# A change to a kernel

A Trainium2 kernel in raw Bass. Each change is traced through the code before it is run; then its result is given, and at the end why.

## The inputs

From the reference program:

~~~python
D_MODEL = 2048
BATCH = 1
SEQ = 256
DEPTH = 2
DEC_BATCH = 8
DEC_SEQ = 8
PAST_LEN = 256
PAGE_SIZE = 128
N_A_LAYERS = DEPTH // 2
N_B_LAYERS = DEPTH - N_A_LAYERS
POOL_WINDOWS = (2, 4, 8, 16)
N_POOL_GROUPS = len(POOL_WINDOWS)
POOL_GROUP_DIM = D_MODEL // N_POOL_GROUPS
POOL_BUF = max(POOL_WINDOWS) - 1
HEAD_DIM = 128
N_HEADS = D_MODEL // HEAD_DIM
N_KV_HEADS = 4
GQA_GROUP = N_HEADS // N_KV_HEADS
N_BRANCH = 3
CMP_BLOCK = 32
CMP_STRIDE = 16
CMP_HIDDEN = HEAD_DIM
SLC_BLOCK = 64
N_SELECT = 16
WINDOW = 512
WIN_QBLOCK = 128
SEL_QBLOCK = 16
N_BUCKETS = 32
MAX_DISTANCE = 128
D_FF = -(-8 * D_MODEL // (3 * 256)) * 256
RMS_EPS = 1e-6
SEL_BIG = 1e3
NEG_INF = -1e30
kernel_name = 'yoco_pool_nsa_decoder_step'
_drawn_inputs = setup_inputs
def setup_inputs(seed: int = 0) -> dict:
    key = jax.random.key(seed)
    ks = jax.random.split(key, 24)
    f32 = jnp.float32
    n_pages = PAST_LEN // PAGE_SIZE
    n_phys = -(-5 * DEC_BATCH * n_pages // 4)
    win_buf = min(WINDOW, PAST_LEN)
    qcols = N_HEADS * HEAD_DIM + N_BRANCH * N_HEADS
    kvcols = N_BRANCH * 2 * N_KV_HEADS * HEAD_DIM
    def nrm(k, shape, scale=1.0):
        return scale * jax.random.normal(k, shape, f32)
    perm = jax.random.permutation(ks[6], n_phys)
    page_table = perm[:DEC_BATCH * n_pages].reshape(DEC_BATCH, n_pages).astype(jnp.int32)
    return {
        'x_prompt': nrm(ks[0], (BATCH, SEQ, D_MODEL)),
        'x_sample': nrm(ks[1], (DEC_BATCH, DEC_SEQ, D_MODEL)),
        'state_pool': nrm(ks[2], (N_A_LAYERS, DEC_BATCH, POOL_BUF, D_MODEL)),
        'cache_cmp_kv': nrm(ks[3], (n_phys, PAGE_SIZE, 2, N_KV_HEADS, HEAD_DIM)),
        'cache_slc_kv': nrm(ks[4], (n_phys, PAGE_SIZE, 2, N_KV_HEADS, HEAD_DIM)),
        'state_win_kv': nrm(ks[5], (DEC_BATCH, win_buf, 2, N_KV_HEADS, HEAD_DIM)),
        'page_table': page_table,
        'norms': 1.0 + nrm(ks[7], (DEPTH, 4, D_MODEL), 0.05),
        'w_pool': nrm(ks[8], (N_A_LAYERS, N_POOL_GROUPS, POOL_GROUP_DIM, POOL_GROUP_DIM), POOL_GROUP_DIM ** -0.5),
        'pool_scale': 1.0 + nrm(ks[9], (N_A_LAYERS, D_MODEL), 0.1),
        'kv_norm': 1.0 + nrm(ks[10], (D_MODEL,), 0.05),
        'w_kv': nrm(ks[11], (D_MODEL, kvcols), D_MODEL ** -0.5),
        'cmp_pos': nrm(ks[12], (2, CMP_BLOCK, HEAD_DIM), 0.1),
        'cmp_w1': nrm(ks[13], (2, CMP_BLOCK, HEAD_DIM, CMP_HIDDEN), (CMP_BLOCK * HEAD_DIM) ** -0.5),
        'cmp_b1': nrm(ks[14], (2, CMP_HIDDEN), 0.01),
        'cmp_w2': nrm(ks[15], (2, CMP_HIDDEN, HEAD_DIM), CMP_HIDDEN ** -0.5),
        'w_q': nrm(ks[16], (N_B_LAYERS, D_MODEL, qcols), D_MODEL ** -0.5),
        'w_o': nrm(ks[17], (N_B_LAYERS, N_HEADS * HEAD_DIM, D_MODEL), (N_HEADS * HEAD_DIM) ** -0.5),
        'rel_bias': nrm(ks[18], (N_BUCKETS, N_HEADS), 0.2),
        'w_ffn_in': nrm(ks[19], (DEPTH, D_MODEL, 2 * D_FF), D_MODEL ** -0.5),
        'w_ffn_out': nrm(ks[20], (DEPTH, D_FF, D_MODEL), D_FF ** -0.5),
    }
def setup_inputs(seed=0):
    import zlib
    import numpy as np
    out = dict(_drawn_inputs(seed))
    spreads = {}
    factors = {'cmp_b1': 8.0}
    for name, (base, spread) in spreads.items():
        noise = np.random.default_rng([zlib.crc32(name.encode()), seed]).standard_normal(out[name].shape)
        drawn = base * np.exp(spread * noise) if base else spread * noise
        out[name] = __import__('jax').numpy.asarray(drawn.astype(out[name].dtype))
    for name, factor in factors.items():
        out[name] = (out[name] * factor).astype(out[name].dtype)
    return out
~~~

## The kernel

This version passes the check below. Parts that the changes do not touch are left out, as marked.

~~~python
from contextlib import ExitStack
import numpy as np
import concourse.bass as bass
from concourse import mybir
F32 = mybir.dt.float32
F32R = mybir.dt.float32r
I32 = mybir.dt.int32
ALU = mybir.AluOpType
ACT = mybir.ActivationFunctionType
AX = mybir.AxisListType
P = 128
D = 2048
KT = D // P
SEQ, DB, DS = 256, 8, 8
NS = DB * DS
NT = SEQ + NS
PAST = 256
PAGE = 128
NPG = PAST // PAGE
# ... lines 20 to 23 left out
BUF = 15
EXT_P = BUF + SEQ
EXT_B = BUF + DS
EXT = EXT_P + DB * EXT_B
NG = 4
GC = KT // NG
NH, NKV, HD = 16, 4, 128
# ... lines 31 to 33 left out
CB, CS = 32, 16
NCMP = (PAST - CB) // CS + 1
# ... lines 36 to 40 left out
NEW = NS
PW = KT * P
PO = HQ * P
P_POOL, P_FFN0 = 0, NG
# ... lines 45 to 47 left out
P_Q = P_KV + N_KVT
N_QT = NH + 1
P_WO = P_Q + N_QT
P_FFN1 = P_WO + KT
TOFF = KT - NG
C_ID, C_IM, C_HS, C_INV, C_RV = 0, 128, 192, 192 + 3 * 128, 192 + 3 * 128 + NG * NT
# ... lines 54 to 58 left out
    lo = (nc.sbuf_base + 31) // 32 * 32
# ... lines 60 to 65 left out
    def at(name, where, shape, dt=F32, off=None):
        n = int(np.prod(shape[1:])) * 4
        start = used.get(where, 0) if off is None else off
        used[where] = start + (n + 31) // 32 * 32
        return nc.alloc_sbuf_tensor_at(name, list(shape), dt, offset=region[where] + start)
    at.used = used
# ... lines 72 to 74 left out
NC4 = NKV * NCMP
SPANS_S = ((0, NC4), (64, SW_S), (64 + SW_S, SW_S))
def rep(ap, n):
    return ap.unsqueeze(1).broadcast_to([ap.shape[0], n, ap.shape[1]])
# ... lines 79 to 82 left out
def build(nc, x, st, gains, consts, onehot, rel, w_pool, w_in0, w_in1, w_out0, w_out1, w_kv, w_q, w_o, flips,
          cmp_data, cmp_w1, cmp_pos, cmp_b1, cmp_w2, slc_k, slc_kv, win_k, win_kv, pages,
          y_out, pool_p_out, pool_s_out, kv_out, win_out):
    at = plan_sbuf(nc)
# ... lines 87 to 91 left out
    ext = at("ext", "HID", [P, KT, EXT], off=0)
# ... lines 93 to 101 left out
    x_hi = at("x_hi", "X", [P, KT, NT], F32R)
    x_lo = at("x_lo", "X", [P, KT, NT], F32R)
    w_raw = at("w_raw", "RAW", [P, 2, PW])
    w_lo = at("w_lo", "LO", [P, 2, PW], F32R)
    w_hi = at("w_hi", "HI", [P, 2, PW], F32R)
    NP_ALL = DB * NPG
    rowsK = (at("rowsK0", "LO", [P, NP_ALL // 2, CS, 32], off=0), at("rowsK1", "RAW", [P, NP_ALL // 2, CS, 32], off=0))
    w1K = at("w1K", "Y", [P, CB, P], off=0)
# ... lines 110 to 112 left out
    w_rawX = at("w_rawX", "X", [P, PW], off=0)
    rowsV = at("rowsV", "HID", [P, NP_ALL, CS, 32], off=0)
    stS = at("stS", "X", [P, KT, DB, BUF], off=KT * NT * 4)
    w1V = at("w1V", "Z", [P, CB, P], off=0)
    sub1 = at("sub1", "Z", [P, DB * NKV, NSUB])
# ... lines 118 to 123 stand in the diff
    fold = at("fold", "X", [P, NSEQ], off=KT * NT * 4 + 2 * 2 * P * 4)
    rowsP = at("rowsP", "X", [P, 2, NKV * SEQ], off=KT * NT * 4 + (2 * 2 * P + NSEQ) * 4)
    vP = at("vP", "RAW", [P, 2, 2, NKV * HD], off=0)
    w_rawY = at("w_rawY", "Y", [P, PW], off=0)
    pastV = at("pastV", "LO", [P, 2, 2, NKV * HD], off=0)
# ... lines 129 to 134 left out
    cst = at("cst", "S", [P, C_INV])
    few = at("few", "S", [P, 8])
    rv, epsc, epsr, b1, b1e = few[:, 0:1], few[:, 1:2], few[:, 2:3], few[:, 3:5], few[:, 5:7]
    ones = at("ones", "S", [P, P])
# ... lines 139 to 141 left out
    acc = at("acc", "S", [P, NT], off=norm_at)
    r = at("r", "S", [P, NT])
    root = acc
    sq = at("sq", "S", [P, 2, NT])
# ... lines 146 to 153 left out
    hcS = at("hcS", "S", [P, 2, DB * NKV * NCMP])
    kcS = at("kcS", "S", [P, DB * NKV * NCMP])
    sub0 = at("sub0", "S", [P, DB * NKV, NSUB])
    hcP = at("hcP", "S", [P, 2, NKV * NCMP])
    tab = at("tab", "S", [NBUCK + 1, NH])
    shared_at = at.used["S"]
# ... lines 160 to 165 stand in the diff
    gT = at("gT", "S", [P, NT])
    gP = at("gP", "S", [P, 2, 3 * NH])
    vC = hcS[:, :, :].rearrange("p c n -> p (c n)")[:, 0:DB // 2 * HD].rearrange("p (n d) -> p n d", n=DB // 2)
    oN = at("oN", "S", [P, P])
    qS = at("qS", "S", [P, DB, NH, DS])
# ... lines 171 to 176 left out
    rootT, rT = rt[:, 0:3], rt[:, 3:6]
    ident = cst[:, C_ID:C_ID + P]
    row_dram = nc.dram_tensor("bias_by_distance", (NH, NL), F32, kind="Internal").ap()
    bias_dram = nc.dram_tensor("bias_rows", (NH, P, NL), F32, kind="Internal").ap()
    ps = nc.alloc_psum_tensor("ps", [P, 8, 512], F32)
    STAT = 7
    THIRDS = 0, P, NT - P
    def group_banks(c):
# ... lines 185 to 198 stand in the diff
    row_out = sem("row_out")
    bias_in, bias_s_in = sem("bias_in"), sem("bias_s_in")
    pastK_in, pastV_in = sem("pastK_in"), sem("pastV_in")
    states_out, rows_out, win_stored, y_stored = sem("states_out"), sem("rows_out"), sem("win_stored"), sem("y_stored")
# ... lines 203 to 209 stand in the diff
    yn_made, h_made, hacc_made, hg_made = sem("yn_made"), sem("h_made"), sem("hacc_made"), sem("hg_made")
    y_pool, y_dve = sem("y_pool"), sem("y_dve")
    xhi_made, x_made, x_used = sem("xhi_made"), sem("x_made"), sem("x_used")
# ... lines 213 to 219 stand in the diff
    rowsPV_made, rowsPK_made = sem("rowsPV_made"), sem("rowsPK_made")
    brow_sum, brow_made, b1_sum, b1_made = sem("brow_sum"), sem("brow_made"), sem("b1_sum"), sem("b1_made")
    hgx_made = sem("hgx_made")
    tab_made, trow_sum, trow_made, mask_set, bias_made = (
        sem(n) for n in ("tab_made", "trow_sum", "trow_made", "mask_set", "bias_made"))
    vt_sum, vt_made, vcp_made = sem("vt_sum"), sem("vt_made"), sem("vcp_made")
    vcs_sum, vcs_made = sem("vcs_sum"), sem("vcs_made")
    g_sum, sig_made, gates_made = sem("g_sum"), sem("sig_made"), sem("gates_made")
    s_made, s_read, max_made, exp_made, rec_made, p_made = (sem(n) for n in ("s_made", "s_read", "max_made",
                                                                             "exp_made", "rec_made", "p_made"))
    t_made, pTa_made, pTb_made, o_made, ohi_made, o_read = (sem(n) for n in ("t_made", "pTa_made", "pTb_made",
# ... lines 231 to 237 left out
    UNITS = NH + DB
    Q0, Q1 = CS, CS + P + CS
    ORDER = tuple(reversed(range(NG)))
# ... lines 241 to 250 left out
    def unit(p):
        b, k = divmod(p, 3)
        return NH + b if k == 1 else 2 * b + k // 2
    def place(u):
        return 3 * (u - NH) + 1 if u >= NH else 3 * (u // 2) + 2 * (u % 2)
    def c_rows(b):
        return slice(64 * (b % 2), 64 * (b % 2) + NC4)
    def is_sample(p):
        return 0 <= p < UNITS and unit(p) >= NH
    ext_s = ext[:, :, EXT_P:EXT].rearrange("p c (b j) -> p c b j", b=DB)
    KV_PARTS = (0, 3, 6, 8, 10, 12, 16, 20, 24)
# ... lines 262 to 269 left out
    def tiles_before(c, half):
        if isinstance(half, int):
            n = c + 2 * half
            return n * GC if n <= NG else n + TOFF
        return half * 2 + (c + TOFF)
    @block.sync
    def _(sp):
        def panel(c, half, src, width):
            slot = c % 2
# ... lines 279 to 287 left out
        def across(c, src, s):
            slot = (c + s) % 2
# ... lines 290 to 308 left out
        def page(p):
            return sp.value_load(pgs[0:1, p:p + 1], min_val=0, max_val=cmp_data.shape[1] - 1)
        sp.dma_start(pgs[:, :], pages[:, :]).then_inc(pages_in, 16)
        sp.dma_start(w1K[:, 0:CS, :], cmp_w1[0, :, 0:CS, :]).then_inc(w1K_in[0], 16)
        sp.wait_ge(pages_in, 16)
        half = NP_ALL // 2
        for p in range(half):
            if p == half // 2:
                sp.dma_start(w1K[:, CS:CB, :], cmp_w1[0, :, CS:CB, :]).then_inc(w1K_in[1], 16)
            sp.dma_start(rowsK[0][:, p, :, :], cmp_data[0, page(p)]).then_inc(cmpK_in[p // (half // 2)], 16)
# ... lines 319 to 334 stand in the diff
        sp.wait_ge(mix_made, NG)
        sp.dma_start(w1V[:, :, :], cmp_w1[1]).then_inc(w1V_in, 16)
        sp.wait_ge(mix_ready, NG)
# ... lines 338 to 392 left out
        for i in range(2, KT):
            panel(P_WO + i, 0, w_o[i], PW)
            if i < DB + 2:
                lo, hi = KV_PARTS[i - 2], KV_PARTS[i - 1]
# ... lines 397 to 408 left out
    def _(act):
        A = nc.scalar.activation
        def hi_split(c, half, width=PW, src=None):
            slot = c % 2
            src = w_raw[:, slot, 0:width] if src is None else src
            act.wait_ge(raw_in[slot], half * 16 + 16 * (c // 2 + 1))
            if not isinstance(half, int) or c + 2 * half >= 2:
                act.wait_ge(tile_made, tiles_before(c - 1, half))
            nc.scalar.copy(w_hi[:, slot, 0:width], src).then_inc(hi_made, 1)
        def tile_wait(c, half):
            act.wait_ge(tile_made, half * 2 + (c + TOFF + 1))
        def squares(m, src, ready, after=lambda i: None):
# ... lines 421 to 427 stand in the diff
            A(epsr[:, :], epsc[:, :], ACT.Sqrt)
        def rms_root(m):
            act.wait_ge(stat_made, m + 1)
            dst, src = (rootT, third_sum(m)[:, :, 0]) if m % 2 else (root[:, :], ps[:, STAT, 0:NT])
            A(dst, src, ACT.Sqrt, bias=epsc[:, 0:1], scale=1.0 / D).then_inc(root_made, 1)
# ... lines 433 to 440 left out
        def gelu(n, c, dst):
            act.wait_ge(cmp_pre, n + 1)
            act.wait_ge(b1_made, c + 1)
            A(dst.rearrange("p (a s) -> p a s", s=NCMP), sub0[:, 0:dst.shape[1] // NCMP, 0:NCMP],
              ACT.Gelu_apprx_tanh, bias=b1e[:, c:c + 1]).then_inc(cmp_hid, 1)
        def ffn(c, m, next_width, free=lambda: None, after=lambda: None):
# ... lines 447 to 489 left out
            def next_split(i):
                if i < KT - 2:
                    hi_split(o + i + 2, 0, PO)
                elif next_width and i == KT - 2:
# ... lines 494 to 501 stand in the diff
                x_high(k, g, i)
                A(y[:, i, :], h[:, i, :], ACT.Copy, scale=gn[:, g, i:i + 1]).then_inc(hg_made, 1)
                if i == 9:
                    hi_split(c + 2, 0)
                if i == 13:
                    hi_split(c + 3, 0)
            squares_pre(a, 0, 8)
            hi_split(c + 4, 0)
            squares_pre(a, 8, KT)
            hi_split(c + 5, 0)
            rms_root(m + 1)
# ... lines 513 to 518 stand in the diff
            for k in range(GC):
                i = ORDER[n] * GC + k
                dst = hg_front[:, (n - 1) * GC + k, :] if n else hg_back[:, k, :]
                A(dst, h[:, i, :], ACT.Copy, scale=gn[:, 0, i:i + 1]).then_inc(hgx_made, 1)
        def histories(lo, hi):
            nc.scalar.copy(ext_s[:, lo:hi, :, 0:BUF], stS[:, lo:hi, :, :]).then_inc(st_set, 1)
        for q in range(4):
            act.wait_ge(x_in[q], 16)
            nc.scalar.square(sq_all[:, q, :], h[:, q * GC:(q + 1) * GC, :].rearrange("p c t -> p (c t)")).then_inc(sqx_made, 1)
            if q == 3:
                act.dma_start(stS[:, :, :, :], st[:, :, :, :]).then_inc(st_in, 16)
# ... lines 530 to 536 stand in the diff
        def save_states(n):
            c = slice(ORDER[n] * GC, (ORDER[n] + 1) * GC)
            act.wait_ge(ext_made, n + 1)
            nc.scalar.copy(stP[:, c, :], ext[:, c, SEQ:EXT_P])
            nc.scalar.copy(stS[:, c, :, :], ext_s[:, c, :, DS:EXT_B]).then_inc(ext_saved, 1)
# ... lines 542 to 546 left out
        def feature(t):
            return ORDER[t // GC] * GC + t % GC
        def pool_tile(t):
# ... lines 550 to 561 stand in the diff
        act.wait_ge(st_set, 1)
        save_states(0)
# ... lines 564 to 566 left out
        act.wait_ge(st_set, 2)
        save_states(1)
# ... lines 569 to 575 stand in the diff
            pool_tile(t)
        act.wait_ge(lo_made, 2)
# ... lines 578 to 585 left out
        act.wait_ge(pages_in, 16)
        act.wait_ge(mix_ready, NG)
        act.wait_ge(states_out, 32)
        for t in range(2 * GC, 3 * GC):
            pool_tile(t)
# ... lines 591 to 603 stand in the diff
        act.wait_ge(vcs_sum, 1)
        for n in range(2):
            last = nc.scalar.copy(vC[c_rows(n), :, :], ps[c_rows(n), 5, :].rearrange("p (n d) -> p n d", d=HD))
# ... lines 607 to 654 left out
        def out_high(p):
            u, bank = unit(p), 6 + p % 2
# ... lines 657 to 663 left out
        def page(p):
            return act.value_load(pgs[0:1, p:p + 1], min_val=0, max_val=slc_kv.shape[0] - 1)
        def out_rows(p):
            act.wait_ge(o_made, p + 1)
            nc.scalar.copy(oN[:, :], ps[:, 6 + p % 2, 0:P]).then_inc(oN_made, 1)
            b = unit(p) - NH + 1
            if b < DB:
                act.wait_ge(o_made, place(NH + b - 1) + 1)
# ... lines 672 to 693 stand in the diff
        squares(5, y, lambda i: act.wait_ge(bank_read[(P_WO + i) % 2], (P_WO + i + TOFF) // 2 + 1),
                lambda i: hi_split(P_WO + i + 2, 0) if i < KT - 1 else None)
        post_and_pre(2, 5, 3, 6, P_FFN1)
# ... lines 697 to 699 left out
    def _(dve):
        V = nc.vector
        chain = [0]
        def link(ins):
            chain[0] += 1
            ins.then_inc(dve_chain, 1)
            dve.wait_ge(dve_chain, chain[0])
        def lo_split(c, half, width=PW, src=None):
            slot = c % 2
            src = w_raw[:, slot, 0:width] if src is None else src
            dve.wait_ge(hi_made, half * 2 + (c + 1))
            V.tensor_tensor(w_lo[:, slot, 0:width], src,
                            w_hi[:, slot, 0:width].bitcast(F32), ALU.subtract).then_inc(lo_made, 1)
        def tile_wait(c, half):
            dve.wait_ge(tile_made, half * 2 + (c + TOFF + 1))
        def rms_recip(m):
            dve.wait_ge(root_made, m + 1)
            if m % 2:
                V.reciprocal(rT, rootT).then_inc(r_made, 1)
                dve.wait_ge(rb_made, m // 2 + 1)
            else:
                V.reciprocal(r[:, :], root[:, :]).then_inc(r_made, 1)
                dve.wait_ge(r_made, m + 1)
        def x_low(k, g, i):
# ... lines 724 to 730 stand in the diff
            def add(i):
                dve.wait_ge(yn_made, 16 * a + i + 1)
# ... lines 733 to 738 stand in the diff
                    lo_split(c + 3, 0)
            rms_recip(m)
            for i in range(KT):
                if i > lag:
                    dve.wait_ge(h_made, KT * a + i - lag)
                V.scalar_tensor_tensor(out=t_add(i), in0=y[:, i, :], scalar=gn[:, g, i:i + 1],
                                       in1=r_post(c), op0=ALU.mult, op1=ALU.mult).then_inc(yn_made, 1)
                if i == 0 or i > lag:
                    add(max(i - lag, 0))
            if lag:
                add(KT - 1)
            for i in range(2, KT):
                if i == 8:
                    lo_split(c + 4, 0)
                dve.wait_ge(sq_made, 16 * m + i + 1)
                if i >= 4:
                    dve.wait_ge(hacc_made, (KT - 2) * a + i - 3)
                total = (acc, r)[i % 2][:, :]
                V.tensor_tensor(total, total, sq[:, i % 2, :], ALU.add).then_inc(hacc_made, 1)
            lo_split(c + 5, 0)
            rms_recip(m + 1)
        def last_norm(a, m, g):
# ... lines 761 to 763 left out
            def add(i):
# ... lines 765 to 784 left out
        link(V.tensor_tensor(sq_all[:, 1, :], sq_all[:, 0, :], sq_all[:, 3, :], ALU.add))
        link(V.tensor_tensor(sq_all[:, 3, 0:2 * NT], sq_all[:, 1, 0:2 * NT], sq_all[:, 1, 2 * NT:4 * NT], ALU.add))
        V.tensor_tensor(acc[:, :], sq_all[:, 3, 0:NT], sq_all[:, 3, NT:2 * NT], ALU.add).then_inc(x_sum, 1)
        def inputs(n):
# ... lines 789 to 796 stand in the diff
        def mix_low(n):
            g = ORDER[n]
# ... lines 799 to 804 left out
        def sample_means(n):
            g = ORDER[n]
            w = 2 ** (g + 1)
            src, bufs = ext_s[:, g * GC:(g + 1) * GC, :, :], (winA, winB)
# ... lines 809 to 813 left out
            for m in range(g + 1):
                d, dst = 2 ** m, bufs[m % 2][:, :, :].rearrange("p c (b j) -> p c b j", b=DB)
                lo = BUF - (w - 2 * d)
                link(V.tensor_tensor(dst[:, :, :, lo:EXT_B], src[:, :, :, lo:EXT_B], src[:, :, :, lo - d:EXT_B - d], ALU.add))
                src = dst
# ... lines 819 to 823 left out
        def prompt_means(n, between=lambda m: None):
# ... lines 825 to 827 left out
            bufs, lo = (postA, postB), BUF
# ... lines 829 to 835 left out
            for m in range(1, g + 1):
                d, src, dst = 2 ** m, bufs[1 - m % 2], bufs[m % 2]
# ... lines 838 to 844 left out
        def cmp_join(n, bank, nseq, pages_apart):
# ... lines 846 to 859 left out
            V.tensor_tensor(sub0[:, 0:nseq, 0:NCMP], sub0[:, 0:nseq, 0:NCMP], s1[:, 0:nseq, 1:NSUB],
                            ALU.add).then_inc(cmp_pre, 1)
        def bias_rows(c, bank):
            dve.wait_ge(brow_sum, c + 1)
            V.tensor_copy(brow[:, :], ps[:, bank, 0:P]).then_inc(brow_made, 1)
        def split_between(m):
# ... lines 866 to 896 stand in the diff
        dve.wait_ge(b1_sum, 1)
        bias_rows(1, 0)
# ... lines 899 to 907 stand in the diff
                n = pairs_before(c, q19, i)
                tile_wait(c, half)
                V.tensor_tensor(sg[:, :], ps[:, banks[0], 0:NT], r[:, :], ALU.mult).then_inc(bank_read[c % 2], 1)
# ... lines 911 to 965 left out
        def scaled(c, half, dst, bank=None):
# ... lines 967 to 1050 left out
        def scores_s(p):
            b, s3, a = unit(p) - NH, p % 3, 2 * (p % 2)
            W = PAST + NEW
# ... lines 1054 to 1080 left out
        def copy_p(p):
# ... lines 1082 to 1084 left out
            if is_sample(p):
                V.tensor_copy(pT[:, p % 2, 512:640], ps[:, 5, 0:P])
                rows = c_rows(unit(p) - NH)
# ... lines 1088 to 1091 left out
        def out_low(p):
            u, bank = unit(p), 6 + p % 2
# ... lines 1094 to 1125 left out
    def _(pool):
        G = nc.gpsimd
        def add_squares(m):
            pool.wait_ge(r_made, m)
# ... lines 1130 to 1136 stand in the diff
                pool.wait_ge(hg_made, KT * a + i + 1)
                pool.wait_ge(xhi_made, KT * k + i + 1)
                G.tensor_tensor(x_lo[:, i, :], y[:, i, :], x_hi[:, i, :].bitcast(F32), ALU.subtract).then_inc(x_made, 1)
        def clear_y(a, k):
            pool.wait_ge(x_made, KT * (k + 1))
            G.memset(y[:, :, :], 0.0).then_inc(y_zero, 1)
        def ffn(m):
# ... lines 1144 to 1148 left out
            with pool.Fori(0, NQ) as q:
# ... lines 1150 to 1152 left out
                pool.dma_start(win_out[b], win_kv[b, DS:PAST].rearrange("t c n -> t (c n)")).then_inc(win_stored, 16)
            a_pairs[0] += HT
            if m == 3:
                pool.wait_ge(cmp_pre, 2)
                pool.dma_start(oh[:, :], onehot[:, :]).then_inc(oh_in, 16)
            add_squares(m)
# ... lines 1159 to 1171 stand in the diff
        x_lows(1, 1)
        pool.wait_ge(trow_made, 1)
        pool.dma_start(row_dram[:, :], trow[:, 0:NL]).then_inc(row_out, 16)
        pool.wait_ge(row_out, 16)
        for n in range(NH // 2):
            pool.wait_ge(tile_made, P_KV + TOFF + 8 + 2 * n)
# ... lines 1178 to 1190 left out
        for p in range(UNITS):
# ... lines 1192 to 1201 left out
            else:
                W = PAST + NEW
# ... lines 1204 to 1216 left out
    def _(pe):
        M = nc.tensor.matmul
        T = nc.tensor.transpose
        def tile(c, half, kt, xh, xl, ready=None, used=None):
            slot = c % 2
            if half is None:
                pe.wait_ge(lo_made, c + 1)
            else:
                pe.wait_ge(lo_made, half * 2 + (c + 1))
                pe.wait_ge(bank_read[slot], half + (c + TOFF) // 2)
            out = ps[:, slot, 0:NT]
            for k in range(kt):
                if ready:
                    ready(k)
                wh, wl = w_hi[:, slot, k * P:(k + 1) * P], w_lo[:, slot, k * P:(k + 1) * P]
                M(out, wh, xh[:, k, :], start=(k == 0), stop=False)
                M(out, wh, xl[:, k, :], start=False, stop=False)
                last = M(out, wl, xh[:, k, :], start=False, stop=(k == kt - 1))
                if used and k < kt - 1:
                    last.then_inc(used, 1)
            last.then_inc(tile_made, 1)
# ... lines 1238 to 1240 left out
        def group(c, k):
            out = [ps[:, b, 0:NT] for b in group_banks(c)]
            for s in range(GC):
                slot = (c + s) % 2
# ... lines 1245 to 1258 left out
        def after_group(c, m, at_step=4, before=lambda: None):
            def sums(k):
                if k == at_step:
                    before()
                    pre_sum(m)
            tile(c + 4, None, KT, x_hi, x_lo, sums)
# ... lines 1265 to 1287 stand in the diff
            M(ps[:, STAT, 0:NT], ones[:, :], r[:, :], start=False, stop=True).then_inc(stat_made, 1)
        def x_ready(k):
            return lambda i: pe.wait_ge(x_made, 16 * k + i + 1)
# ... lines 1291 to 1311 left out
        def compress(bank, w1, rows, half, j):
            w = NP_ALL * 16
            return M(ps[:, bank + j // CS, half * w:(half + 1) * w], w1[:, j, :], rows[:, :, j % CS, :],
                     start=(j % CS == 0), stop=(j % CS == CS - 1))
# ... lines 1316 to 1321 left out
        def turn_bias(bank, c):
            pe.wait_ge(brow_made, c + 1)
            M(ps[:, bank, P:P + 1], brow[:, :], ones[:, 0:1], start=True, stop=True).then_inc(b1_sum, 1)
# ... lines 1325 to 1331 stand in the diff
        stay_warm(16)
        pe.wait_ge(w1K_in[0], 16)
        pe.wait_ge(cmpK_in[0], 16 * (NP_ALL // 4))
        keys(0, 0, CS)
        pe.wait_ge(w1K_in[1], 16)
        keys(0, CS, CB)
        pe.wait_ge(cmpK_in[1], 16 * (NP_ALL // 4))
# ... lines 1339 to 1352 stand in the diff
            pe.wait_ge(lo_made, s + 1)
            pe.wait_ge(mix_ready, s + 1)
# ... lines 1355 to 1366 left out
        pe.wait_ge(bank_read[0], KT // 2)
        pos_bias(0, 1, w1V)
        def values(half, lo, hi):
            n = NP_ALL // 2
            pe.wait_ge(cmpV_in[half], 16 * n)
# ... lines 1372 to 1387 stand in the diff
        across_rows(3, P_KV)
        pe.wait_ge(cmp_hid, 2)
        for b in range(DB):
            last = M(ps[c_rows(b), 5, b // 2 * HD:(b // 2 + 1) * HD], hcS[:, 1, b * NC4:(b + 1) * NC4], w2[:, 1, :],
# ... lines 1392 to 1411 left out
        def crow_part(c, w1, lo, hi):
            halves = w1[:, :, :].rearrange("p (a j) f -> p a j f", a=2)
            for j in range(lo, hi):
                for n in range(2):
                    o, q = n * NKV * SEQ // 2 + j, 64 * (j % 2) + 32 * n
                    rows = rowsP[:, c, o:o + NKV * SEQ // 2 - CS + 1:CS]
# ... lines 1418 to 1426 left out
        def turn_values(n):
            br, t = n // 2, n % 2
            for v in range(NKV):
                src = kv_tile((br + 1) * 2 * NKV + NKV + v)[:, t * P:(t + 1) * P]
# ... lines 1431 to 1444 left out
        for br in range(NBR):
# ... lines 1446 to 1462 left out
        def new_values():
            pe.wait_ge(vt_made, 2)
            for br in range(2):
                for v in range(NKV):
                    src = kv_tile((br + 1) * 2 * NKV + NKV + v)[:, SEQ:NT]
                    last = M(ps[br * NS:(br + 1) * NS, 5, v * HD:(v + 1) * HD], src, ident, start=True, stop=True)
            last.then_inc(vt_sum, 1)
        def kT(br, v):
            return kv_tile((br + 1) * 2 * NKV + v)
        def scores(p):
# ... lines 1473 to 1475 left out
            if u < NH:
# ... lines 1477 to 1481 left out
                M(ps[:, a + 1, Q1:Q1 + SEQ], q1, kT(1, v)[:, 0:SEQ], start=True, stop=True).then_inc(s_made, 1)
                return
            b = u - NH
            if b == 0:
                pe.wait_ge(qS_made, 1)
# ... lines 1487 to 1492 stand in the diff
                    M(ps[rows, a + br, 0:PAST], q, pastK[:, br, v, :], start=True, stop=True)
# ... lines 1494 to 1502 stand in the diff
                pe.wait_ge(pTa_made, p)
                pe.wait_ge(pTb_made, p)
            o = sc[:, p % 3, :]
            if not is_sample(p):
# ... lines 1507 to 1513 left out
            W = PAST + NEW
            for br in range(2):
                for t in range(2):
                    n = br * 2 + t
                    lo = 64 + br * (W + NEW) + t * P
# ... lines 1519 to 1524 left out
        def outputs(p):
            u, bank = unit(p), 6 + p % 2
            pe.wait_ge(pTa_made, p + 1)
            pe.wait_ge(pTb_made, p + 1)
            if p >= 2:
                pe.wait_ge(o_read, p - 1)
            t = pT[:, p % 2, :]
            if u < NH:
                v = slice((u // GQ) * HD, (u // GQ + 1) * HD)
                O = ps[:, bank, 0:SEQ]
                M(O, vP[:, 0, 0, v], t[:, 0:256], start=True, stop=False)
                M(O, vP[:, 1, 0, v], t[:, 256:512], start=False, stop=False)
                M(O, vCP[:, v], t[:, 768:1024], start=False, stop=False)
                M(O[:, P:SEQ], vP[:, 0, 1, v], t[:, 512:640], start=False, stop=False)
                M(O[:, P:SEQ], vP[:, 1, 1, v], t[:, 640:768], start=False, stop=True).then_inc(o_made, 1)
                return
            b = u - NH
            pe.wait_ge(pastV_in, 48 * (b + 1))
            if b == 0:
                pe.wait_ge(vcs_made, 1)
            def head(n):
                return slice(n * HD, (n + 1) * HD), ps[32 * n:32 * n + 32, bank, 0:HD]
            for br in range(2):
                for k in range(2):
                    for n in range(NKV):
                        v, O = head(n)
                        c0 = (br * 2 + k) * P + 32 * n
                        M(O, t[:, c0:c0 + 32], pastV[:, br, k, v], start=(br == 0 and k == 0), stop=False)
            for n in range(NKV):
                v, O = head(n)
                M(O, t[:, 512 + 32 * n:544 + 32 * n], vN[:, v], start=False, stop=False)
            M(ps[:, bank, 0:HD], t[c_rows(b), 768:896], vC[c_rows(b), b // 2, :], start=False, stop=True).then_inc(o_made, 1)
        def turn_outputs(p):
            pe.wait_ge(oN_made, unit(p) - NH + 1)
            T(ps[:, 6 + p % 2, P:2 * P], oN[:, :], ident).then_inc(oN_sum, 1)
        for s in range(UNITS + 4):
# ... lines 1561 to 1564 left out
            if s == 1:
                new_values()
# ... lines 1567 to 1580 stand in the diff
        stay_warm(1)
        across_rows(5, P_FFN1)
# ... lines 1583 to 1601 left out
    for br in range(NBR):
# ... lines 1603 to 1630 left out
    consts, hot, flip = shape_constants()
# ... lines 1632 to 1675 left out
~~~

## The check

Each version is built for the chip and then run in the instruction-level simulator with its race detector on. The run must end, and the outputs must be finite and agree with the reference within bounds. A version can fail by a data race, a semaphore race, a deadlock, NaN or inf, wrong values, a read of memory that it has not written, or a refusal by the build. The simulator fills memory that was never written with NaN and refuses most reads of bytes that still belong to an earlier tile.

## Change 1, to the kernel above

~~~diff
--- before.py
+++ after.py
@@ -118,6 +118,7 @@
     brow = at("brow", "Z", [P, P])
     winA = at("winA", "Z", [P, GC, DB * EXT_B], off=0)
     winB = at("winB", "Z", [P, GC, DB * EXT_B])
+    sq_wide = at("sq_wide", "X", [P, 2 * KT * NT], off=0)
     w1Kp = at("w1Kp", "RAW", [P, CB, P], off=0)
     w1Vp = at("w1Vp", "Z", [P, CB, P], off=0)
     crow = at("crow", "X", [P, 2, 2 * P], off=KT * NT * 4)
@@ -160,6 +161,7 @@
     postA = at("postA", "S", [P, GC, BUF + SEQ])
     postB = at("postB", "S", [P, GC, BUF + SEQ])
     inv = at("inv", "S", [P, NG, CS])
+    w_rawS = at("w_rawS", "S", [P, PW], off=shared_at)
     at.used["S"] = shared_at
     vCP = at("vCP", "S", [P, NKV * HD])
     biasC = at("biasC", "S", [P, 2, NH, NCMP])
@@ -185,14 +187,18 @@
         return 1 - c % 2, 2, 3, 4
     def third_sum(m):
         return ps[:, STAT - 2:STAT + 1, 0:1] if m > 1 else ps[:, STAT, 0:3].unsqueeze(2)
+    rx = ps[:, 5, 0:NT]
+    def sq_group(n):
+        lo = (KT + ORDER[n] * GC) * NT
+        return sq_wide[:, lo:lo + GC * NT].rearrange("p (c t) -> p c t", c=GC)
     def r_post(c):
         return ps[:, c % 2, 0:NT]
     sem = nc.alloc_semaphore
     x_in, const_in, st_in = [sem("x_in%d" % n) for n in range(4)], sem("const_in"), sem("st_in")
     cmp_half = sem("cmp_half")
     inv_in, w1K_in, sqx_made, x_sum = sem("inv_in"), [sem("w1K_in0"), sem("w1K_in1")], sem("sqx_made"), sem("x_sum")
-    gain_in, pos_in = sem("gain_in"), sem("pos_in")
-    pages_in, cmpK_in = sem("pages_in"), [sem("cmpK_in0"), sem("cmpK_in1"), sem("cmpK_in2")]
+    gain_in, pos_in, ident_in = sem("gain_in"), sem("pos_in"), sem("ident_in")
+    pages_in, cmpK_in = sem("pages_in"), [sem("cmpK_in%d" % n) for n in range(4)]
     w1V_in, cmpV_in = sem("w1V_in"), [sem("cmpV_in0"), sem("cmpV_in1")]
     raw_in = [sem("raw_in0"), sem("raw_in1")]
     w1Vp_in, w1Kp_in, oh_in, trow_out = sem("w1Vp_in"), sem("w1Kp_in"), sem("oh_in"), sem("trow_out")
@@ -203,7 +209,7 @@
     hi_made, lo_made, tile_made = sem("hi_made"), sem("lo_made"), sem("tile_made")
     bank_read = [sem("bank_read0"), sem("bank_read1")]
     hid_hi_made, hid_made, y_zero = sem("hid_hi_made"), sem("hid_made"), sem("y_zero")
-    set_made, acc_made = sem("set_made"), sem("acc_made")
+    set_made, acc_made, acc_sum_made = sem("set_made"), sem("acc_made"), sem("acc_sum_made")
     sq_made, stat_made, root_made, r_made = (sem(n) for n in ("sq_made", "stat_made",
                                                                        "root_made", "r_made"))
     rb_made = sem("rb_made")
@@ -213,7 +219,7 @@
     silu_made, sgr_made = sem("silu_made"), sem("sgr_made")
     st_set, ext_made, ext_saved = sem("st_set"), sem("ext_made"), sem("ext_saved")
     mix_made, mixhi_made, mix_ready = sem("mix_made"), sem("mixhi_made"), sem("mix_ready")
-    inputs_made, pooled = sem("inputs_made"), sem("pooled")
+    pooled, pad_set, rx_made = sem("pooled"), sem("pad_set"), sem("rx_made")
     cmp_sum, cmp_pre, cmp_hid, kc_sum, kc_made = (sem(n) for n in ("cmp_sum", "cmp_pre", "cmp_hid", "kc_sum",
                                                                    "kc_made"))
     crow_sum, crow_made, fold_made = sem("crow_sum"), sem("crow_made"), sem("fold_made")
@@ -319,16 +325,16 @@
         for i in range(4):
             sp.dma_start(h[:, i * GC:(i + 1) * GC, :], x[:, i * GC:(i + 1) * GC, :]).then_inc(x_in[i], 16)
         for p in range(half):
-            sp.dma_start(rowsK[1][:, p, :, :], cmp_data[0, page(half + p)]).then_inc(cmpK_in[2], 16)
+            sp.dma_start(rowsK[1][:, p, :, :], cmp_data[0, page(half + p)]).then_inc(cmpK_in[2 + p // (half // 2)], 16)
+        sp.dma_start(w_rawS[:, :], w_pool[ORDER[1]]).then_inc(raw_in[1], 16)
         sp.wait_ge(stat_made, 1)
         sp.dma_start(w_rawX[:, :], w_pool[ORDER[0]]).then_inc(raw_in[0], 16)
-        sp.dma_start(cst[:, :], consts[:, 0:C_INV]).then_inc(const_in, 16)
         sp.dma_start(rv[:, :], consts[:, C_RV:C_RV + 1], allow_slow_non_contiguous=True).then_inc(const_in, 16)
         sp.dma_start(b1[:, :], cmp_b1[:, :]).then_inc(const_in, 16)
         sp.dma_start(w2[:, :, :], cmp_w2[:, :, :]).then_inc(const_in, 16)
         sp.dma_start(tab[0:NBUCK, :], rel[:, :]).then_inc(const_in, 16)
         sp.wait_ge(lo_made, 1)
-        sp.dma_start(w_rawX[:, :], w_pool[ORDER[1]]).then_inc(raw_in[1], 16)
+        sp.dma_start(w_rawX[:, :], w_pool[1]).then_inc(raw_in[1], 16)
         sp.wait_ge(cmp_sum, 1)
         panel(2, 0, w_pool[ORDER[2]], PW)
         panel(3, 0, w_pool[ORDER[3]], PW)
@@ -421,7 +427,7 @@
             for i in range(KT):
                 ready(i)
                 if i >= 2:
-                    act.wait_ge(acc_made, KT * (m // 2) + i)
+                    act.wait_ge(acc_made, KT * (m // 2 - 1) + i)
                 nc.scalar.square(sq[:, i % 2, :], src[:, i, :]).then_inc(sq_made, 1)
                 after(i)
         def sqrt_table():
@@ -494,8 +500,12 @@
                     hi_split(o + i + 2, 0, next_width)
             sqrt_table()
             squares(m, y, lambda i: act.wait_ge(bank_read[(o + i) % 2], (o + i + TOFF) // 2 + 1), next_split)
-        def post_and_pre(a, m, k, g, c):
+        def first_hidden():
+            gelu(0, 0, hcS[:, 0, :])
+            sqrt_table()
+        def post_and_pre(a, m, k, g, c, behind_root=lambda: None):
             rms_root(m)
+            behind_root()
             hi_split(c + 1, 0)
             for i in range(KT):
                 act.wait_ge(h_made, KT * a + i + 1)
@@ -513,6 +523,7 @@
         act.dma_start(gn[:, :, :], gains[:, :, :]).then_inc(gain_in, 16)
         act.dma_start(inv[:, :, :], consts[:, C_INV:C_RV].rearrange("p (g t) -> p g t", g=NG)[:, :, 0:CS]).then_inc(inv_in, 16)
         act.dma_start(pos[:, :, :], cmp_pos[:, :, :]).then_inc(pos_in, 16)
+        act.dma_start(cst[:, :], consts[:, 0:C_INV]).then_inc(ident_in, 16)
         act.wait_ge(set_made, 1)
         sqrt_table()
         def gained(n):
@@ -530,7 +541,8 @@
         act.wait_ge(gain_in, 16)
         gained(0)
         gained(1)
-        rms_root(0)
+        act.wait_ge(stat_made, 1)
+        A(rootT, ps[:, STAT, 0:3], ACT.Sqrt, bias=epsc[:, 0:1], scale=1.0 / D).then_inc(root_made, 1)
         gained(2)
         act.wait_ge(st_in, 16)
         histories(3 * GC, KT)
@@ -550,12 +562,12 @@
             act.wait_ge(tile_made, t + 1)
             n = feature(t)
             A(y[:, n, :], ps[:, t % 2, 0:NT], ACT.Copy, scale=gn[:, G_POOL, n:n + 1]).then_inc(bank_read[t % 2], 1)
-        def square_y(t):
-            act.wait_ge(pooled, t // GC + 1)
-            act.wait_ge(bank_read[t % 2], t // 2 + 1)
-            if t >= 2:
-                act.wait_ge(acc_made, t)
-            nc.scalar.square(sq[:, t % 2, :], y[:, feature(t), :]).then_inc(sq_made, 1)
+        def squares_y(n):
+            act.wait_ge(pooled, n + 1)
+            for b_ in range(2):
+                act.wait_ge(bank_read[b_], (n + 1) * GC // 2)
+            c = slice(ORDER[n] * GC, (ORDER[n] + 1) * GC)
+            nc.scalar.square(sq_group(n), y[:, c, :]).then_inc(sq_made, GC)
         def past_values(p):
             at_page = act.value_load(pgs[0:1, p:p + 1], min_val=0, max_val=cmp_data.shape[1] - 1)
             act.dma_start(rowsV[:, p, :, :], cmp_data[1, at_page]).then_inc(cmpV_in[0], 16)
@@ -569,7 +581,7 @@
         save_states(2)
         hi_split(0, 0, src=w_rawX[:, :])
         save_states(3)
-        hi_split(1, 0, src=w_rawX[:, :])
+        hi_split(1, 0, src=w_rawS[:, :])
         pool_tile(0)
         mix_high(1)
         for t in range(1, GC):
@@ -591,13 +603,12 @@
             past_values(2 * (t - 2 * GC) + 1)
         for n in range(GC):
             pool_tile(3 * GC + n)
-            square_y(n)
-        for t in range(GC, KT):
-            square_y(t)
+            if n == 1:
+                squares_y(0)
+        for n in range(1, NG):
+            squares_y(n)
         hi_split(P_FFN0, 0)
-        gelu(0, 0, hcS[:, 0, :])
-        sqrt_table()
-        post_and_pre(0, 1, 0, 2, P_FFN0)
+        post_and_pre(0, 1, 0, 2, P_FFN0, first_hidden)
         ffn(P_FFN0, 3, PW, after=lambda: gelu(1, 1, hcS[:, 1, :]))
         post_and_pre(1, 3, 1, G_KV, P_KV)
         hi_split(P_KV + 6, 0)
@@ -672,22 +683,32 @@
                 for n in range(NPG):
                     act.dma_start(pastV[:, 0, n, :], slc_kv[page(b * NPG + n), :, 1, :]).then_inc(pastV_in, 16)
                 act.dma_start(pastV[:, 1, :, :], win_kv[b, :, 1, :].rearrange("(t p) n -> p t n", p=P)).then_inc(pastV_in, 16)
+        def hi_half(n):
+            slot, part = P_WO % 2, slice(n * PW // 2, (n + 1) * PW // 2)
+            if n == 0:
+                act.wait_ge(raw_in[slot], 16 * (P_WO // 2 + 1))
+                act.wait_ge(tile_made, tiles_before(P_WO - 1, 0))
+                act.wait_ge(s_read, place(NH // 2 - 1) + 1)
+            last = nc.scalar.copy(w_hi[:, slot, part], w_raw[:, slot, part])
+            if n:
+                last.then_inc(hi_made, 1)
         for s in range(UNITS + 4):
             if s >= 4:
                 out_high(s - 4)
+            if s == UNITS + 1:
+                out_rows(s - 3)
             if 2 <= s < UNITS + 2:
                 copy_p(s - 2)
             if s < UNITS:
                 exps(s)
+            if s in (UNITS - 3, UNITS - 2):
+                hi_half(s - (UNITS - 3))
             if s == 0:
                 act.wait_ge(vt_sum, 5)
                 nc.scalar.copy(vN[:, :], ps[:, 5, :]).then_inc(vt_made, 1)
-            if is_sample(s - 3):
+            if s <= UNITS and is_sample(s - 3):
                 out_rows(s - 3)
-            if s == UNITS:
-                act.wait_ge(s_read, place(NH // 2 - 1) + 1)
-                hi_split(P_WO, 0)
-            if s == UNITS + 1:
+            if s == UNITS + 2:
                 act.wait_ge(s_read, UNITS)
                 hi_split(P_WO + 1, 0, src=w_rawY[:, :])
         sqrt_table()
@@ -724,7 +745,7 @@
             dve.wait_ge(xhi_made, 16 * k + i + 1)
             V.scalar_tensor_tensor(out=x_lo[:, i, :], in0=h[:, i, :], scalar=gn[:, g, i:i + 1],
                                    in1=x_hi[:, i, :].bitcast(F32), op0=ALU.mult, op1=ALU.subtract).then_inc(x_made, 1)
-        def post_norm(a, m, g, c):
+        def post_norm(a, m, g, c, at_seven=lambda: None):
             lag = 0 if c == P_FFN0 else 1
             def t_add(i):
                 return ps[:, STAT - i % 2 * lag, 0:NT]
@@ -733,6 +754,8 @@
                 V.tensor_tensor(h[:, i, :], h[:, i, :], t_add(i), ALU.add).then_inc(h_made, 1)
                 if i == 2:
                     lo_split(c + 1, 0)
+                if i == 7:
+                    at_seven()
                 if i == 11:
                     lo_split(c + 2, 0)
                 if i == 15:
@@ -789,8 +812,8 @@
             c = slice(ORDER[n] * GC, (ORDER[n] + 1) * GC)
             src = hg_front[:, (n - 1) * GC:n * GC, :] if n else hg_back
             dve.wait_ge(hgx_made, (n + 1) * GC)
-            V.tensor_tensor(ext[:, c, BUF:EXT_P], src[:, :, 0:SEQ], rep(r[:, 0:SEQ], GC), ALU.mult)
-            rs = rep(r[:, SEQ:NT], GC).rearrange("p c (b j) -> p c b j", b=DB)
+            V.tensor_tensor(ext[:, c, BUF:EXT_P], src[:, :, 0:SEQ], rep(rx[:, 0:SEQ], GC), ALU.mult)
+            rs = rep(rx[:, SEQ:NT], GC).rearrange("p c (b j) -> p c b j", b=DB)
             V.tensor_tensor(ext_s[:, c, :, BUF:EXT_B], src[:, :, SEQ:NT].rearrange("p c (b j) -> p c b j", b=DB), rs,
                             ALU.mult).then_inc(ext_made, 1)
             dve.wait_ge(ext_made, n + 1)
@@ -866,31 +889,43 @@
             if m == 0:
                 lo_split(3, 0)
         bias_rows(0, 4)
-        rms_recip(0)
+        dve.wait_ge(root_made, 1)
+        V.reciprocal(rT, rootT).then_inc(r_made, 1)
+        dve.wait_ge(rx_made, 1)
         inputs(0)
         sample_means(0)
         inputs(1)
         inputs(2)
         mix_low(0)
-        inputs(3)
         dve.wait_ge(cmp_half, 1)
         lo_split(0, 0, src=w_rawX[:, :])
+        inputs(3)
         sample_means(1)
         mix_low(1)
-        lo_split(1, 0, src=w_rawX[:, :])
+        lo_split(1, 0, src=w_rawS[:, :])
         sample_means(2)
         mix_low(2)
         sample_means(3)
         lo_split(2, 0)
         mix_low(3)
+        dve.wait_ge(pad_set, 1)
         prompt_means(0, split_between)
         for n in range(1, NG):
             prompt_means(n)
+        dve.wait_ge(sq_made, 2 * GC)
+        link(V.tensor_tensor(sq_group(1), sq_group(0), sq_group(1), ALU.add))
+        dve.wait_ge(sq_made, 3 * GC)
+        link(V.tensor_tensor(sq_group(2), sq_group(1), sq_group(2), ALU.add))
+        dve.wait_ge(sq_made, 4 * GC)
+        link(V.tensor_tensor(sq_group(3), sq_group(2), sq_group(3), ALU.add))
+        two = sq_group(3)
+        link(V.tensor_tensor(two[:, 0:2, :], two[:, 0:2, :], two[:, 2:4, :], ALU.add))
+        V.tensor_tensor(acc[:, :], two[:, 0, :], two[:, 1, :], ALU.add).then_inc(acc_sum_made, 1)
         def hidden_bias(c, col):
             dve.wait_ge(b1_sum, c + 1)
             V.scalar_tensor_tensor(out=b1e[:, c:c + 1], in0=col, scalar=1.0 / 32, in1=b1[:, c:c + 1], op0=ALU.mult,
                                    op1=ALU.add).then_inc(b1_made, 1)
-        dve.wait_ge(const_in, 16 * 5)
+        dve.wait_ge(const_in, 16 * 4)
         hidden_bias(0, ps[:, 4, P:P + 1])
         cmp_join(0, 2, DB * NKV, True)
         dve.wait_ge(brow_made, 1)
@@ -899,9 +934,10 @@
         lo_split(P_FFN0, 0)
         hidden_bias(1, ps[:, 0, P:P + 1])
         dve.wait_ge(b1_made, 2)
-        dve.wait_ge(kc_sum, 1)
-        V.tensor_copy(kcS[:, :], ps[:, 2, 0:DB * NKV * NCMP]).then_inc(kc_made, 1)
-        post_norm(0, 1, 1, P_FFN0)
+        def copy_kcS():
+            dve.wait_ge(kc_sum, 1)
+            V.tensor_copy(kcS[:, :], ps[:, 2, 0:DB * NKV * NCMP]).then_inc(kc_made, 1)
+        post_norm(0, 1, 1, P_FFN0, copy_kcS)
         def ffn(c, next_width, after=lambda: None):
             def pair(q19, i, w, banks=(c % 2, (c + 1) % 2), first=True, second=True):
                 half = q19 + i
@@ -1130,7 +1166,7 @@
             G.memset(acc[:, :], 0.0).then_inc(acc_made, 1)
             for i in range(KT - 1):
                 pool.wait_ge(sq_made, 16 * (m - 1) + i + 1)
-                pool.wait_ge(acc_made, KT * (m // 2) + i + 1)
+                pool.wait_ge(acc_made, KT * (m // 2 - 1) + i + 1)
                 G.tensor_tensor(acc[:, :], acc[:, :], sq[:, i % 2, :], ALU.add).then_inc(acc_made, 1)
         def x_lows(a, k):
             for i in range(KT):
@@ -1159,13 +1195,13 @@
         a_pairs = [0]
         G.memset(epsc[:, :], EPS).then_inc(hid_made, 1)
         G.memset(ones[:, :], 1.0)
-        G.memset(postA[:, :, 0:BUF], 0.0)
-        G.memset(postB[:, :, 0:BUF], 0.0)
         G.memset(ext[:, :, 0:BUF], 0.0).then_inc(set_made, 1)
         pool.wait_ge(ext_saved, NG)
         pool.dma_start(pool_p_out[:, :, :], stP[:, :, :]).then_inc(states_out, 16)
         pool.dma_start(pool_s_out[:, :, :, :], stS[:, :, :, :]).then_inc(states_out, 16)
-        add_squares(1)
+        pool.wait_ge(lo_made, 2)
+        G.memset(postA[:, :, 0:BUF], 0.0)
+        G.memset(postB[:, :, 0:BUF], 0.0).then_inc(pad_set, 1)
         x_lows(0, 0)
         clear_y(0, 0)
         ffn(3)
@@ -1265,23 +1301,23 @@
             pe.wait_ge(bank_read[c % 2], (c + 4 + TOFF) // 2 - 1)
             tile(c + 5, None, KT, x_hi, x_lo)
         def acc_sum(m):
-            pe.wait_ge(acc_made, KT * (m // 2 + 1))
-            for n, t in enumerate(THIRDS if m > 1 else ()):
+            pe.wait_ge(acc_made, KT * (m // 2))
+            for n, t in enumerate(THIRDS):
                 M(third_sum(m)[:, n], acc[:, t:t + P], ones[:, 0:1], start=True, stop=False)
             pe.wait_ge(sq_made, KT * m)
             for n, t in enumerate(THIRDS):
-                if m == 1:
-                    M(third_sum(m)[:, n], acc[:, t:t + P], ones[:, 0:1], start=True, stop=False)
                 last = M(third_sum(m)[:, n], sq[:, (KT - 1) % 2, t:t + P], ones[:, 0:1], start=False, stop=True)
             last.then_inc(stat_made, 1)
+        def spread_root(bank):
+            done = 0
+            for n, t in enumerate(THIRDS):
+                last = M(ps[:, bank, done:t + P], rT[:, n:n + 1].broadcast_to([P, P]), ident[:, done - t:P],
+                         start=True, stop=True)
+                done = t + P
+            return last
         def across_rows(m, c):
             pe.wait_ge(r_made, m + 1)
-            done = 0
-            for n, t in enumerate(THIRDS):
-                last = M(ps[:, c % 2, done:t + P], rT[:, n:n + 1].broadcast_to([P, P]), ident[:, done - t:P],
-                         start=True, stop=True)
-                done = t + P
-            last.then_inc(rb_made, 1)
+            spread_root(c % 2).then_inc(rb_made, 1)
         def pre_sum(m):
             pe.wait_ge(hacc_made, (KT - 2) * (m // 2))
             M(ps[:, STAT, 0:NT], ones[:, :], acc[:, :], start=True, stop=False)
@@ -1325,7 +1361,8 @@
         def keys(q, lo, hi):
             w, n = NP_ALL * 8, NP_ALL // 4
             for j in range(lo, hi):
-                last = M(ps[:, 2 + j // CS, q * w:(q + 1) * w], w1K[:, j, :], rowsK[0][:, q * n:(q + 1) * n, j % CS, :],
+                last = M(ps[:, 2 + j // CS, q * w:(q + 1) * w], w1K[:, j, :],
+                         rowsK[q // 2][:, (q % 2) * n:(q % 2 + 1) * n, j % CS, :],
                          start=(j % CS == 0), stop=(j % CS == CS - 1))
             return last
         pe.wait_ge(set_made, 1)
@@ -1339,14 +1376,20 @@
         keys(1, 0, CS)
         pe.wait_ge(pos_in, 16)
         pos_bias(4, 0, w1K)
-        keys(1, CS, CS + 4)
+        keys(1, CS, CB).then_inc(cmp_half, 1)
+        pe.wait_ge(cmpK_in[2], 16 * (NP_ALL // 4))
+        keys(2, 0, 4)
         pe.wait_ge(x_sum, 1)
-        M(ps[:, STAT, 0:NT], ones[:, :], acc[:, :], start=True, stop=True).then_inc(stat_made, 1)
-        keys(1, CS + 4, CB).then_inc(cmp_half, 1)
-        pe.wait_ge(cmpK_in[2], 16 * (NP_ALL // 2))
-        for j in range(CB):
-            last = compress(2, w1K, rowsK[1], 1, j)
-        last.then_inc(cmp_sum, 1)
+        for n, t in enumerate(THIRDS):
+            last = M(ps[:, STAT, n:n + 1], acc[:, t:t + P], ones[:, 0:1], start=True, stop=True)
+        last.then_inc(stat_made, 1)
+        keys(2, 4, 8)
+        pe.wait_ge(r_made, 1)
+        pe.wait_ge(ident_in, 16)
+        spread_root(5).then_inc(rx_made, 1)
+        keys(2, 8, CB)
+        pe.wait_ge(cmpK_in[3], 16 * (NP_ALL // 4))
+        keys(3, 0, CB).then_inc(cmp_sum, 1)
         turn_bias(4, 0)
         for s in range(NG):
             g = ORDER[s]
@@ -1372,16 +1415,21 @@
             for j in range(lo, hi):
                 last = compress(5, w1V, rowsV[:, half * n:(half + 1) * n, :, :], half, j)
             return last
-        values(0, 0, 24)
+        values(0, 0, 30)
         turn_bias(0, 1)
-        acc_sum(1)
-        values(0, 24, CB)
+        pe.wait_ge(acc_sum_made, 1)
+        for n, t in enumerate(THIRDS):
+            last = M(third_sum(1)[:, n], acc[:, t:t + P], ones[:, 0:1], start=True, stop=True)
+        last.then_inc(stat_made, 1)
+        values(0, 30, CB)
+        values(1, 0, 2)
+        pe.wait_ge(b1_made, 2)
+        across_rows(1, P_FFN0)
+        values(1, 2, 12)
         pe.wait_ge(cmp_hid, 1)
         M(ps[:, 2, 0:DB * NKV * NCMP], w2[:, 0, :], hcS[:, 0, :], start=True, stop=True).then_inc(kc_sum, 1)
-        values(1, 0, 4)
-        pe.wait_ge(b1_made, 2)
-        across_rows(1, P_FFN0)
-        values(1, 4, CB).then_inc(cmp_sum, 1)
+        values(1, 12, CB).then_inc(cmp_sum, 1)
+        pe.wait_ge(kc_made, 1)
         ffn(P_FFN0, 0, 2, 0)
         acc_sum(3)
         stay_warm(1)
@@ -1487,6 +1535,8 @@
             pe.wait_ge(pastK_in, 48 * (b + 1))
             def stacked(v):
                 return qS[:, b, v * GQ:(v + 1) * GQ, :].rearrange("p h i -> p (h i)"), slice(32 * v, 32 * v + 32)
+            M(ps[:, a, PAST + NEW:PAST + NEW + NC4], qS[:, b, :, :].rearrange("p h i -> p (h i)"),
+              kcS[:, b * NC4:(b + 1) * NC4], start=True, stop=True)
             for br in range(2):
                 for v in range(NKV):
                     q, rows = stacked(v)
@@ -1494,9 +1544,8 @@
             for br in range(2):
                 for v in range(NKV):
                     q, rows = stacked(v)
-                    M(ps[rows, a + br, PAST:PAST + NEW], q, kT(br, v)[:, SEQ:NT], start=True, stop=True)
-            M(ps[:, a, PAST + NEW:PAST + NEW + NC4], qS[:, b, :, :].rearrange("p h i -> p (h i)"),
-              kcS[:, b * NC4:(b + 1) * NC4], start=True, stop=True).then_inc(s_made, 1)
+                    last = M(ps[rows, a + br, PAST:PAST + NEW], q, kT(br, v)[:, SEQ:NT], start=True, stop=True)
+            last.then_inc(s_made, 1)
         def transposes(p):
             pe.wait_ge(p_made, p + 1)
             if p:
@@ -1567,14 +1616,22 @@
             if s == 2:
                 pe.wait_ge(vcp_made, 1)
                 pe.wait_ge(vt_made, 5)
-            if is_sample(s - 4):
+            if s >= UNITS and is_sample(s - 4):
+                turn_outputs(s - 4)
+            if 3 <= s < UNITS + 3:
+                outputs(s - 3)
+            if s < UNITS and is_sample(s - 4):
                 turn_outputs(s - 4)
             if 2 <= s < UNITS + 2:
                 transposes(s - 2)
-            if 3 <= s < UNITS + 3:
-                outputs(s - 3)
-        pe.wait_ge(o_read, UNITS)
-        with pe.Fori(0, KT // 2) as i:
+        def heads_ready(k):
+            if k == 0:
+                pe.wait_ge(o_read, UNITS - 1)
+            if k == unit(UNITS - 1):
+                pe.wait_ge(o_read, UNITS)
+        tile(P_WO, 0, KT, x_hi, x_lo, heads_ready)
+        tile(P_WO + 1, 0, KT, x_hi, x_lo)
+        with pe.Fori(1, KT // 2) as i:
             for j in range(2):
                 tile(P_WO + j, i, KT, x_hi, x_lo)
         acc_sum(5)
~~~

### Trace

1. Hunks in order.
- `sq_wide` added: region X, offset 0, 2·16·320·4 = 40960 bytes.
- `w_rawS` added: region S at `shared_at`, 8192 bytes, over `postA`/`postB`.
- `rx` (PSUM bank 5) and `sq_group` added. Semaphores `ident_in`, `acc_sum_made`, `pad_set`, `rx_made` added; `cmpK_in` becomes four; `inputs_made` dropped.
- SP: rowsK[1] loads split over `cmpK_in[2]`/`[3]`; new `w_rawS` load on `raw_in[1]`; `cst` load leaves SP; the second `w_rawX` load now reads `w_pool[1]`, still on `raw_in[1]`.
- ACT: `acc_made` counts lowered by KT, `cst` load on `ident_in`, root of three columns, `squares_y`, `hi_split(1)` from `w_rawS`, gelu moved behind the root, `hi_half`, `out_rows` order.
- DVE: `rx` in `inputs`, `inputs(3)` later, wide square sums, `const_in` 5 to 4, `copy_kcS` inside `post_norm`.
- Pool: `add_squares(1)` removed, pads set after `lo_made` 2.
- PE: first statistic in thirds, `spread_root(5)`, keys in quarters, values split anew, compressed scores first, `turn_outputs` order, first w_o pair peeled off.

2. `sq_wide` bytes. `sq_group(n)` starts at `(KT + ORDER[n] * GC) * NT`, so all four groups lie in bytes 20480 to 40960, the span of `x_lo`. `stS` is at 20480, with 16·8·15·4 = 7680 bytes. Can a square overwrite it before it is stored? ACT runs `act.wait_ge(states_out, 32)` ahead of the tiles from 2·GC on, and `squares_y(0)` comes later on that queue. Can Pool write `x_lo` before DVE has summed? Pool waits `hg_made`, which ACT raises after waiting `h_made`, which DVE raises after its sums. Closed both ways.

3. `postA` is 4·271·4 = 4336 bytes, placed as 4352; `postB` runs from 4352 to 8688, so `w_rawS` (0 to 8192) covers parts of both. Its readers are ACT's `hi_split(1, 0, src=w_rawS[:, :])` and DVE's `lo_split(1, ...)`; the latter waits `hi_made` and raises `lo_made` to 2. Pool waits `lo_made` 2, sets the pads and raises `pad_set`; DVE waits `pad_set` 1 before `prompt_means`. `inv` starts at 8704, clear of it. Closed for the reuse after the readers. Whether another early buffer shares those bytes lies in omitted lines.

4. `raw_in[1]`. Each use of slot 1 counts 16: `act.wait_ge(raw_in[slot], half * 16 + 16 * (c // 2 + 1))`. For c = 1 the wait is 16; for c = 3 it is 32; for c = 5 it is 48. The increments printed are now:
- `sp.dma_start(w_rawS[:, :], w_pool[ORDER[1]]).then_inc(raw_in[1], 16)`
- after `sp.wait_ge(lo_made, 1)`: `sp.dma_start(w_rawX[:, :], w_pool[1]).then_inc(raw_in[1], 16)`
- the load of `panel(3, 0, w_pool[ORDER[3]], PW)`.
Before the change, there was one load for c = 1 and then the panel. Now there are two loads before the panel. Does anything consume the extra one? `hi_split(1)` reads `w_rawS`, and no printed line reads `w_pool[1]` from `w_rawX`; `panel(2, 0, w_pool[ORDER[2]], PW)` loads that same group, ORDER being (3, 2, 1, 0). The extra 16 is not absorbed by a changed wait.

5. Is the wait for 16 of `hi_split(1)` tied to the `w_rawS` load? ACT reaches it after `save_states(3)`, which waits `ext_made` 4. DVE raises that in `inputs(3)`, now placed after `lo_split(0, 0, src=w_rawX[:, :])`, the increment that makes `lo_made` 1. Thus `lo_made` is 1 before ACT makes this wait, and SP may already have issued the `w_rawX` load. SP does not wait for the `w_rawS` load between the two. Both add to one semaphore while both can be in flight. The Trainium skill's DMA page says that completion is not first-in first-out per issuing engine, and that two DMAs in flight sharing one semaphore let a wait pass before the earlier has landed. So 16 can be reached with parts of either load. Nothing closes this; it is a wait that different increments can meet.

6. For c = 3: the wait is 32, and the two pool loads alone give 32. ACT then reads `w_raw[:, 1, :]` with no order against the DMA of `panel(3)`. `act.wait_ge(tile_made, tiles_before(2, 0))` is a wait for 8 tiles, which orders PE and not SP's load. The surplus stays: c = 5 waits 48 where its own load brings the total to 64. The unneeded write to `w_rawX` (bytes 0 to 8192 of `x_hi`) also lacks an exact completion wait before `x_high`. The read for c = 3 is a data race behind the fault of step 5. With ordinary timing the data may well have landed, so values could look right.

7. `raw_in[0]`: the `w_rawX` load gives 16 and `panel(2)` gives 32, as c = 0 and c = 2 ask. Consistent.

8. `const_in`: rv, b1, w2 and tab make 4·16, matching `16 * 4`. `cst` is now covered by PE's `pe.wait_ge(ident_in, 16)` before `spread_root(5)`. Other `const_in` waits, if any, are in lines left out.

9. Statistics. `add_squares(m)` gives 16 increments. With m = 1 gone, m = 3 starts at count 0: `KT * (m // 2 - 1)` = 0, and `acc_sum(3)` waits 16. `squares_y` gives GC four times, 16 in all, so `sq_made` bases for m = 3 hold. THIRDS (0, 128, 192) cover 320 columns. `rx` in bank 5 is written before `rx_made` and read by `inputs`; `values` writes bank 5 only after the pooling matmuls, which follow those inputs. Closed.

10. Keys: quarters q = 0..3 use w = 128 columns each and `rowsK[q // 2]`, 4 pages per quarter; `cmpK_in[2]` and `[3]` get 4·16 each and the waits ask 64. Closed.

11. Key projection. `copy_kcS` at i = 7 waits `kc_sum`; PE raises it after `values(1, 2, 12)` and `cmp_hid`, and `first_hidden` follows `rms_root(1)` on ACT. `across_rows(1)` precedes both, so no cycle. PE waits `kc_made` before the FFN reuses banks.

12. Attention end, UNITS = 24. The last sample unit is p = 22. PE `outputs(22)` runs at s = 25, ACT `out_rows(22)` at s = 25, PE `turn_outputs(22)` at s = 26. `outputs(22)` needs the copy that ACT makes at s = 24. No cycle. `hi_half` runs at s = 21 and 22 and waits `s_read` of place(7)+1 = 12, already reachable. `heads_ready` waits UNITS at k = unit(23) = 15, the head finished last.

13. Weighing: the surplus load on `raw_in[1]` is present on every schedule. The first wait it spoils is that of `hi_split(1)`, where either load can supply the 16; the unordered read for c = 3 follows later. Nothing deadlocks, since the count is too high and not too low. The forecast is a semaphore race, with a data race on `w_raw` slot 1 as the second possibility.

Verdict before the run: it fails with a semaphore race (chance of passing: 5 in 100).

### Result

The version failed with a data race.

~~~text
RaceCondition: Single-core race (core 0)
WRITE(x_hi_61) without proper synchronization with prior op WRITE(w_rawX_72) that updates raw_in1 to 32, but this WRITE only waited on raw_in1 >= 16. The prior op is SDMA packets on HWDGE queue of SP (qSPDynamicHW) engines 0,1,2,3,4,5,6,7,8,9,10,11,12,13,14,15 (#29 on engine 0).
Prior Instruction I-373 :  SP DMACopy wait:S[lo_made]>=1 out=[dt.float32@w_rawX_72_set:[[2048, 128], [1, 2048]]] in=[dt.float32@w_pool_dram_set+262144:[[2048, 128], [1, 2048]]] queue=qSPDynamicHW mode=Copy oob_is_err=True cce_op=AluOpType.bypass single_packet=False ant_dge_precooked=True  update:S[raw_in1]+=16
Current Instruction I-1351 : ACT TensorCopy wait:S[mix_made]>=3 out=[dt.float32r@x_hi_61_set+1280:[[5120, 128], [320, 4], [1, 256]]] in=[dt.float32@ext_54_set+1835:[[7280, 128], [455, 4], [1, 256]]] 
~~~

## Trying a fix

Steps 4 to 6 found this: the surplus `w_pool[1]` load into `w_rawX_72`, which raises `raw_in1` to 32, is the prior write. ACT's write of `x_hi_61` follows only a wait for 16. `panel(2, 0, w_pool[ORDER[2]], PW)` already supplies that weight, so the surplus load must go.

~~~diff
--- before.py
+++ after.py
@@ -335,5 +335,4 @@
         sp.dma_start(tab[0:NBUCK, :], rel[:, :]).then_inc(const_in, 16)
         sp.wait_ge(lo_made, 1)
-        sp.dma_start(w_rawX[:, :], w_pool[1]).then_inc(raw_in[1], 16)
         sp.wait_ge(cmp_sum, 1)
         panel(2, 0, w_pool[ORDER[2]], PW)
~~~

Slot 1 then counts 16 for `w_rawS` and 32 for `panel(3)`, as `hi_split` asks, and nothing writes `w_rawX` after its first load. `sp.wait_ge(lo_made, 1)` stays and closes no cycle, since that count needs only earlier loads. The order of `panel(3)` after the wait for 16 rests on left-out lines, but the passing version likely relied on the same order. A later fault in the many other hunks could still show. Chance of passing: 85 in 100.

The patched version passed the check.

The run confirms that removing the load clears the report; it was not run on a chip. The patch cures the fault and gives up no overlap. It keeps `sp.wait_ge(lo_made, 1)` before `panel(2)`; the forecast's "needs only earlier loads" leaves out engine work and ACT's `ident_in` load, both behind that count. Its "nothing writes `w_rawX` after its first load" holds for that name alone, since `x_hi` is later written on the same bytes. The order of `panel(3)` was guessed from left-out lines, and no run tested the other hunks alone.

## Why change 1 failed

The deciding rule, from the Trainium skill's DMA page, is that a DMA's data has landed only at its full completion count. Before the change the second `w_rawX` load gave the first 16 on `raw_in[1]`, and `hi_split(1)` waited for that and read it, ahead of the write that the message names. On a chip a late landing would put raw weights over `x_hi`, so the hazard is real, though likely seldom met.

The trace in hindsight. Step 6 held the reported fault but treated it as an aside. It said that the unneeded write "also lacks an exact completion wait before `x_high`", which gives the bytes but names a later writer, and it did not look for the first write of those bytes. The reported write, which copies from `ext`, comes earlier. `x_hi` and `w_rawX` both sit at the start of region X, and `ORDER` puts group 1 third, at element 4·320 = 1280, below 2048. That arithmetic was available before the run.

Steps 5 and 13 ranked the shared `raw_in[1]` first. Nothing waits on `raw_in[1]` between the two loads, but the extra load waits for `lo_made` 1. That follows the full count of the first `w_rawX` load, which SP issues after the `w_rawS` load, on the same queue and in the same shape, so on the same 16 engines. By the same page an engine's increment lands only after that engine's earlier writes. The 16 of `w_rawS` therefore come first, and "Nothing closes this" in step 5 and "either load can supply the 16" in step 13 are false. The check reported the data race instead, and counted the extra load as the one reaching 32; step 13's second possibility named `w_raw` slot 1, not `x_hi`.

Step 6's early pass of the c = 3 wait follows from the printed counts. The patched version has no surplus, since the extra load is gone; its `panel(3)` still stands behind the wait for `lo_made` 1, and the waits inside `panel` are not printed.

To carry over. When a change moves a load to a new buffer but leaves a load into the old one, list every later access to the old bytes under any name, and check that each is ordered, directly or through other waits, after that load's full completion.
